# A change to a kernel

A Trainium2 kernel in Tile. Each change is traced through the code before it is run; then its result is given, and at the end why.

## The inputs

From the reference program:

~~~python
D_MODEL = 1024
BATCH = 1
SEQ = 512
DEPTH = 1
DA_HEADS = 8
DA_DH = 64
DA_QK = DA_HEADS * 2 * DA_DH
DA_V = DA_HEADS * 2 * DA_DH
DA_QBLOCK = 128
ROPE_THETA = 10000.0
GDN_HEADS = 8
GDN_DK = 128
GDN_DV = 128
GDN_QK = GDN_HEADS * GDN_DK
GDN_VW = GDN_HEADS * GDN_DV
GDN_CONV_DIM = 2 * GDN_QK + GDN_VW
CONV_K = 5
GDN_CHUNK = 64
N_EXPERTS = 16
EXPERT_FF = 2048
CAP_FACTOR = 2
NORM_EPS = 1e-6
IN_WIDTH = 2 * DA_QK + DA_V + GDN_CONV_DIM + GDN_VW + 4 * GDN_HEADS + 2 * D_MODEL
CHUNK = 64
Q_BLOCK = 128
A_HEADS = 4
A_HEAD_DIM = 128
A_WIDTH = A_HEADS * A_HEAD_DIM
A_KV_RANK = 128
IDX_HEADS = 8
IDX_DIM = 64
TOPK_MAX = 256
B_HEADS = 4
B_KEY_DIM = 128
B_VAL_DIM = 128
B_WIDTH = B_HEADS * B_VAL_DIM
B_FORGET = B_HEADS * B_KEY_DIM
D_MIX = A_WIDTH + B_WIDTH
REL_BUCKETS = 32
REL_MAX_DIST = 256
DEEPNORM_ALPHA = (2.0 * DEPTH) ** 0.25
DEEPNORM_BETA = (8.0 * DEPTH) ** -0.25
LN_EPS = 1e-5
RMS_EPS = 1e-6
D_IN_PROJ = int(sum(n for _, n in _SPLITS))
def setup_inputs(seed=0):
    out = dict(first_inputs(seed))
    for name, value in second_inputs(seed + 1).items():
        if name != "x":
            out[name + "_2"] = value
    return out
def setup_inputs(seed=0):
    import zlib
    import numpy as np
    out = dict(_drawn_inputs(seed))
    spreads = {}
    factors = {'gdn_norm_w': 5.323,
     'lambda_q1': 5.717,
     'lambda_k1': 8.0,
     'subln_w': 4.576,
     'norm2_w': 4.173,
     'norm_f_w': 2.734,
     'w_uk_2': 3.175,
     'kv_norm_g_2': 8.0,
     'rel_bias_2': 8.0,
     'lb_logits_2': 4.594,
     'hgrn_norm_g_2': 5.81,
     'ln_b_2': 2.87}
    for name, (base, spread) in spreads.items():
        noise = np.random.default_rng([zlib.crc32(name.encode()), seed]).standard_normal(out[name].shape)
        drawn = base * np.exp(spread * noise) if base else spread * noise
        out[name] = __import__('jax').numpy.asarray(drawn.astype(out[name].dtype))
    for name, factor in factors.items():
        out[name] = (out[name] * factor).astype(out[name].dtype)
    return out
~~~

## The kernel

This version passes the check below. Parts that the changes do not touch are left out, as marked.

~~~python
import math
from contextlib import ExitStack
import numpy as np
import concourse.bass as bass
import concourse.tile as tile
from concourse import mybir
from concourse._compat import with_exitstack
F32 = mybir.dt.float32
F32R = mybir.dt.float32r
I32 = mybir.dt.int32
AF = mybir.ActivationFunctionType
ALU = mybir.AluOpType
AX = mybir.AxisListType
PSUM = bass.MemoryType.PSUM
S, D = 512, 1024
KD = D // 128
NT = S // 128
EPS = 1e-6
LAMBDA_INIT = 0.8 - 0.6 * math.exp(0.0)
_CONST_COLS = {}
def _constants():
    cols, at = [], 0
    def put(name, a):
        nonlocal at
        a = np.asarray(a, np.float32).reshape(128, -1)
        _CONST_COLS[name] = (at, a.shape[1])
        cols.append(a)
        at += a.shape[1]
# ... lines 29 to 44 left out
    for l, m in enumerate((16, 8, 4, 2, 1)):
        ok = (s_ // (2 * m) == t_ // (2 * m)) & (s_ % (2 * m) < m) & (t_ % (2 * m) >= m)
        lm[:, l] = np.tile(ok, (4, 1))
    put("lmask", lm)
    return np.ascontiguousarray(np.concatenate(cols, 1))
def _buckets():
    rel = np.arange(1024) - 511
    n = np.abs(rel)
    nf = np.maximum(n, 1).astype(np.float32)
    large = 8 + (np.log(nf / np.float32(8)) / np.float32(math.log(256 / 8)) * np.float32(8)).astype(np.int32)
    b = np.where(rel > 0, 16, 0) + np.where(n < 8, n, np.minimum(large, 15))
    return np.ascontiguousarray((b[None, :] == np.arange(32)[:, None]).astype(np.float32))
GATES = (1, 1, 1, 0, 4, 0, 0, 0, 1)
CONST = _constants()
BUCKETS = _buckets()
def build(ctx, tc, a, out, stop=None, dump=None):
    nc = tc.nc
    def bcast_rows(ap, n):
        return bass.AP(tensor=ap.tensor, offset=ap.offset, ap=[[0, 128]] + [[1, n]])
    cp = ctx.enter_context(tc.tile_pool(name="consts", bufs=1))
    cst = cp.tile([128, CONST.shape[1]], F32, name="cst")
    nc.sync.dma_start(cst[:, :128], a["const"][:, :128])
    def C(name):
        o, n = _CONST_COLS[name]
        return cst[:, o:o + n]
    ident, ones = C("ident"), C("ones")
    def power(o, i, e):
        ex = C("neghalf" if e < 0 else "half")
        if len(o.shape) == 3:
            ex = ex[:, :, None]
        nc.gpsimd.tensor_tensor(o, i, ex.to_broadcast(list(o.shape)), op=ALU.pow)
    pre = ctx.enter_context(ExitStack())
    pp = pre.enter_context(tc.tile_pool(name="psum", bufs=2, space=PSUM))
    def bank(tag, bufs=None):
        return pp.tile([128, 512], F32, name="ps_" + tag, tag=tag, bufs={"mm": 3, "ga": 2, "gs": 3}[tag])
    xp = pre.enter_context(tc.tile_pool(name="xp", reuse_waits="tile", bufs=1))
    wp = pre.enter_context(tc.tile_pool(name="wp", reuse_waits="tile", bufs=2))
    hT_hi = xp.tile([128, KD, S], F32R, name="hT_hi")
    hT_lo = xp.tile([128, KD, S], F32R, name="hT_lo")
    colv = cp.tile([128, 128], F32, name="colv")
    cvw = cp.tile([128, 120], F32, name="cvw")
    dtb = cp.tile([128, 2, 8], F32, name="dtb")
    nea = cp.tile([128, 2, 8], F32, name="nea")
    COL = {}
    x_t = a["x"][0].rearrange("(t p) d -> p t d", p=128)
    gp = pre.enter_context(tc.tile_pool(name="gp", reuse_waits="tile", bufs=1))
    ab_ctx = ExitStack()
    ap_ = ab_ctx.enter_context(tc.tile_pool(name="pab", reuse_waits="tile", bufs=1))
    with tc.tile_pool(name="ph", reuse_waits="tile", bufs=2) as hp:
        xts = []
        wraw = ap_.tile([128, KD, 32], F32, name="abraw", bufs=1)
        nc.scalar.dma_start(wraw, a["w_in"][0].rearrange("(k p) n -> p k n", p=128)[:, :, 7168:7200])
        abh = ap_.tile([128, KD, 32], F32R, name="abhi", bufs=1)
        nc.scalar.copy(abh, wraw)
        abl = ap_.tile([128, KD, 32], F32R, name="ablo", bufs=1)
        nc.vector.tensor_sub(abl, wraw, abh.bitcast(F32))
        for t in range(NT):
            xt = hp.tile([128, D], F32, name="xt", bufs=4)
# ... lines 103 to 105 left out
        rows = hp.tile([128, 128], F32, name="rows", bufs=1)
# ... lines 107 to 113 left out
        crow = hp.tile([128, 128], F32, name="crow", bufs=1)
# ... lines 115 to 118 left out
        ps = bank("gs")
        nc.tensor.transpose(ps[:, :128], rows, ident)
        nc.vector.tensor_copy(colv, ps[:, :128])
        st = hp.tile([128, 2, NT], F32, name="st", bufs=1)
        junk = hp.tile([128, D], F32, name="junk", bufs=1)
# ... lines 124 to 136 left out
        ps = bank("ga")
# ... lines 138 to 141 left out
    def dmp(name, ap):
        if dump and name in dump:
            nc.gpsimd.dma_start(dump[name], ap)
# ... lines 145 to 148 left out
    def wblock(src, c0, n=256, lo_on=None):
        raw = wp.tile([128, KD, 256], F32, name="wraw", bufs=2)
        nc.sync.dma_start(raw[:, :, :n], src[:, :, c0:c0 + n])
        hi = wp.tile([128, KD, 256], F32R, name="whi", bufs=2)
        nc.scalar.copy(hi[:, :, :n], raw[:, :, :n])
        lo = wp.tile([128, KD, 256], F32R, name="wlo", bufs=2)
        (lo_on or nc.vector).tensor_sub(lo[:, :, :n], raw[:, :, :n], hi[:, :, :n].bitcast(F32))
        return hi, lo
    def proj_cm(ps, w, m, xhi, xlo):
        hi, lo = w
        for k in range(KD):
            f, l = k == 0, k == KD - 1
            wh, wl = hi[:, k, m * 128:(m + 1) * 128], lo[:, k, m * 128:(m + 1) * 128]
            nc.tensor.matmul(ps, wh, xhi[:, k], start=f, stop=False)
            nc.tensor.matmul(ps, wh, xlo[:, k], start=False, stop=False)
            nc.tensor.matmul(ps, wl, xhi[:, k], start=False, stop=l)
    def proj_tm(ps, w, t, xhi, xlo):
        hi, lo = w
        tt = slice(t * 128, (t + 1) * 128)
        for k in range(KD):
            f, l = k == 0, k == KD - 1
            nc.tensor.matmul(ps, xhi[:, k, tt], hi[:, k], start=f, stop=False)
            nc.tensor.matmul(ps, xhi[:, k, tt], lo[:, k], start=False, stop=False)
            nc.tensor.matmul(ps, xlo[:, k, tt], hi[:, k], start=False, stop=l)
    C_QA, C_KA, C_VA, C_G, C_Z, C_AB, C_GA, C_GG = 0, 1024, 2048, 3072, 6144, 7168, 7200, 8224
    dp = ctx.enter_context(tc.tile_pool(name="dram", bufs=1, space=bass.MemoryType.DRAM))
    d_g = dp.tile([8, 2, S], F32, name="d_g")
    d_b = dp.tile([8, 2, S], F32, name="d_b")
    gcum = gp.tile([128, NT, 2, 8], F32, name="gcum")
    eg = gp.tile([128, NT, 2, 8], F32, name="eg")
    ngc = gp.tile([128, NT, 2, 8], F32, name="ngc")
    gl = gp.tile([128, NT, 2, 8], F32, name="gl")
    ekd = gp.tile([128, NT, 2, 8], F32, name="ekd")
    ps = bank("mm")
# ... lines 183 to 186 left out
    abr = ap_.tile([32, S], F32, name="abr")
    nc.scalar.copy(abr, ps[:32])
    ps = bank("ga")
    for t in range(NT):
        nc.tensor.transpose(ps[:, t * 32:(t + 1) * 32], abr[:, t * 128:(t + 1) * 128], ident[:32, :32])
    ps = ps[:, :128].rearrange("p (t c) -> p t c", t=NT)
    gbt = ap_.tile([128, NT, 32], F32, name="gbt")
    av = ap_.tile([128, NT, 16], F32, name="av")
    t0 = ap_.tile([128, NT, 16], F32, name="t0")
    t1 = ap_.tile([128, NT, 16], F32, name="t1")
    t2 = ap_.tile([128, NT, 16], F32, name="t2")
# ... lines 198 to 202 left out
    nc.scalar.activation(t0, t0, AF.Exp, scale=-1.0)
# ... lines 204 to 211 left out
    grow = ap_.tile([32, NT, 384], F32, name="grow")
    for t in range(NT):
        ps = bank("ga")
# ... lines 215 to 222 left out
    ps = bank("ga")
# ... lines 224 to 236 left out
    d_o = dp.tile([2, 8, 128, NT, 128], F32, name="d_o")
    gdn_ctx = pre.enter_context(ExitStack())
    gdn_close = gdn_ctx.close
    rg = gdn_ctx.enter_context(tc.tile_pool(name="gdn", reuse_waits="tile", bufs=1))
    XFs = []
    for i in range(1):
        t = rg.tile([128, 16, 128], F32, name=f"XF{i}")
        nc.gpsimd.memset(t, 0.0)
        XFs.append(t)
    def conv_silu(ps, tile_no, dst):
        acc = rg.tile([128, S], F32, name="cacc", tag="w512", bufs=3)
        th = rg.tile([128, S], F32, name="cth", tag="w512", bufs=3)
        def wj(j):
            return cvw[:, j * 24 + tile_no:j * 24 + tile_no + 1]
        nc.scalar.activation(acc, ps, AF.Copy, scale=wj(2))
# ... lines 252 to 256 left out
        nc.scalar.activation(th, acc, AF.Tanh, scale=0.5)
        nc.vector.scalar_tensor_tensor(dst, th, 1.0, acc, op0=ALU.add, op1=ALU.mult)
    def gdn(b):
        XF = XFs[0]
        h0 = 2 * b
        qk = [rg.tile([128, 2, S], F32, name="qk", bufs=4) for _ in range(2)]
        ktok = rg.tile([128, 2, NT, 128], F32, name="ktok", bufs=2)
        vtok = rg.tile([128, 2, NT, 128], F32, name="vtok", bufs=2)
        ssq = rg.tile([128, 2, 2, NT], F32, name="ssq", bufs=2)
        d_n = dp.tile([2, 2 * NT, 4, 32, 32], F32, name="d_n", bufs=2)
        d_s = dp.tile([2, S], F32, name="d_s", bufs=2)
        NM, QE = {}, {}
        def channel(w, which, j):
            ps = bank("mm")
            proj_cm(ps, w, j, hT_hi, hT_lo)
            dst = qk[j][:, which]
            conv_silu(ps, which * 8 + h0 + j, dst)
            sq = rg.tile([128, S], F32, name="sq", tag="w512", bufs=3)
            nc.scalar.activation(sq, dst, AF.Square)
            ps = bank("ga")
            for t in range(NT):
                nc.tensor.matmul(ps[:, t:t + 1], sq[:, t * 128:(t + 1) * 128], ones[:, 0:1], start=True, stop=True)
            nc.vector.tensor_scalar(ssq[:, which, j], ps[:, :NT], 4 * EPS, None, op0=ALU.add)
        wk = wblock(w_in, C_G + 1024 + h0 * 128, lo_on=nc.gpsimd)
        for j in range(2):
# ... lines 282 to 286 left out
            N2 = rg.tile([128, 2, NT, 128], F32, name="NM", bufs=3)
            for e in range(2):
                E = QE[e, j] = rg.tile([128, NT, 128], F32, name="E", bufs=8)
                N = NM[e, j] = N2[:, e]
# ... lines 291 to 301 left out
        ssr = rg.tile([8, 128], F32, name="ssr", bufs=2)
        nc.scalar.copy(ssr, pst[:8, :128])
        nc.sync.dma_start(d_s.rearrange("j (t c) -> (j t) c", t=NT), ssr)
        nb = rg.tile([64, 2, 32], F32, name="nb", bufs=2)
# ... lines 306 to 308 left out
        bq = rg.tile([64, 2, 32], F32, name="bq", bufs=2)
# ... lines 310 to 312 left out
        isc = rg.tile([128, 2, NT], F32, name="isc", bufs=2)
# ... lines 314 to 320 left out
        raw = rg.tile([64, 32, 32], F32, name="raw", tag="ppA")
# ... lines 322 to 325 left out
        L = rg.tile([64, 32, 32], F32, name="L", tag="ppB")
        tmp = rg.tile([64, 256], F32, name="tmp")
# ... lines 328 to 331 left out
        X = rg.tile([64, 32, 32], F32, name="X", tag="ppA")
# ... lines 333 to 341 left out
        XT = rg.tile([64, 32, 32], F32, name="XT", tag="ppB")
# ... lines 343 to 353 left out
        for j in range(2):
            ps = bank("mm")
            proj_cm(ps, wv, j, hT_hi, hT_lo)
            vT = rg.tile([128, S], F32, name="vT", tag="w512", bufs=3)
# ... lines 358 to 364 left out
        zs = rg.tile([128, NT, 256], F32, name="zs", bufs=2)
        for t in range(0, NT, 2):
# ... lines 367 to 369 left out
            th = rg.tile([128, 2, 256], F32, name="zth", tag="w512", bufs=3)
            nc.scalar.activation(th, ps, AF.Tanh, scale=0.5)
            nc.vector.scalar_tensor_tensor(zs[:, t:t + 2], th, 1.0, ps, op0=ALU.add, op1=ALU.mult)
        d_f = dp.tile([2, 8, 4, 32, 32], F32, name="d_f", bufs=2)
        d_c = dp.tile([2, 8, 4, 32, 32], F32, name="d_c", bufs=2)
# ... lines 375 to 378 left out
        C64 = rg.tile([128, 16, 64], F32, name="C64")
# ... lines 380 to 386 left out
        B = [slice(32 * k, 32 * k + 32) for k in range(4)]
        Co = [slice(0, 32), slice(32, 64), slice(0, 32), slice(32, 64)]
        ps = bank("gs").rearrange("p (u c) -> p u c", u=8)[:, :, :32]
# ... lines 390 to 394 left out
        TU = rg.tile([128, 8, 32], F32, name="TU")
# ... lines 396 to 411 left out
        H = [slice(0, 64), slice(64, 128)]
        ps = bank("gs").rearrange("p (u c) -> p u c", u=8)
# ... lines 414 to 416 left out
        TU2 = rg.tile([128, 8, 64], F32, name="TU2")
        nc.vector.tensor_copy(TU2, ps)
        ps = bank("gs").rearrange("p (u c) -> p u c", u=8)
# ... lines 420 to 424 left out
        oacc = rg.tile([128, 2, NT, 128], F32, name="oacc")
        St = [[None, None], [None, None]]
        seen = set()
        for s in range(NT):
            for j in range(2):
                for e in range(2):
# ... lines 431 to 437 left out
                    rr = rg.tile([128, 128], F32, name="rr", bufs=4)
# ... lines 439 to 456 left out
                    vn = rg.tile([128, 128], F32, name="vn", bufs=4)
# ... lines 458 to 463 left out
                    if s < NT - 1:
                        kd = rg.tile([128, 128], F32, name="kd", bufs=4)
                        nc.vector.tensor_scalar(kd, ktok[:, j, c], ekd[:, c, e, h:h + 1], None, op0=ALU.mult)
                        nc.tensor.matmul(psx[:, 0:128], kd, vn, start=True, stop=True)
                        Sn = rg.tile([128, 128], F32, name="St", bufs=8)
# ... lines 469 to 474 left out
        ms = rg.tile([128, 3, 2, NT], F32, name="ms", bufs=2)
        ogs = [rg.tile([128, NT, 128], F32, name="og", bufs=2) for _ in range(2)]
# ... lines 477 to 488 left out
    d_gt = dp.tile([2, 8, 128, S], F32, name="d_gt")
    def gates(i, m2_, pool):
        wg = wblock(w_in, (C_GG, C_GA)[i] + 256 * m2_, lo_on=nc.gpsimd)
        for m in range(2):
            pg = bank("mm")
            proj_cm(pg, wg, m, hT_hi, hT_lo)
            th = pool.tile([128, S], F32, name="gth", bufs=1)
            nc.scalar.activation(th, pg, AF.Tanh, scale=0.5)
            nc.sync.dma_start(d_gt[i, 2 * m2_ + m], th)
# ... lines 498 to 500 left out
        for _ in range(GATES[b]):
            gates(*todo.pop(0), rg)
        gdn(b)
    for _ in range(GATES[4]):
# ... lines 505 to 510 left out
    at = atp_ctx.enter_context(tc.tile_pool(name="attn", reuse_waits="tile", bufs=1))
    lam = gp.tile([128, 1], F32, name="lam")
    lv = at.tile([128, 4, 64], F32, name="lv")
    for i, nm in enumerate(("lambda_q1", "lambda_k1", "lambda_q2", "lambda_k2")):
        nc.gpsimd.dma_start(lv[:, i], bcast_rows(a[nm], 64))
    lj = at.tile([128, 2, 64], F32, name="lj")
    ls = at.tile([128, 4], F32, name="ls")
# ... lines 518 to 523 left out
    def rope(dst, ps, t):
        pv = ps.rearrange("p t (g c) -> p t g c", g=4)
        dv = dst.rearrange("p t (g c) -> p t g c", g=4)
        sw = at.tile([128, 2, 4, 64], F32, name="sw", bufs=2)
        for i in range(2):
            cb = cosb[:, t + i, None, :].to_broadcast([128, 4, 64])
            nc.vector.tensor_mul(dv[:, i], pv[:, i], cb)
            for hf in range(2):
                o, q = slice(32 * hf, 32 * hf + 32), slice(32 - 32 * hf, 64 - 32 * hf)
                sb = sinb[:, t + i, None, o].to_broadcast([128, 4, 32])
                nc.vector.tensor_mul(sw[:, i, :, o], pv[:, i, :, q], sb)
        nc.vector.tensor_add(dst, dst, sw.rearrange("p t g c -> p t (g c)"))
    def attention(b):
        wq_, wk_, wv_ = (wblock(w_in, c + 256 * b, lo_on=nc.gpsimd) for c in (C_QA, C_KA, C_VA))
        va = at.tile([128, NT, 256], F32, name="va", bufs=2)
        qr = at.tile([128, NT, 256], F32, name="qr", bufs=2)
        kr = at.tile([128, NT, 256], F32, name="kr", bufs=2)
# ... lines 541 to 549 left out
        for j in range(2):
            qs = at.tile([128, 2, S], F32R, name="qs", bufs=2)
            kh = at.tile([128, 2, S], F32R, name="kh", bufs=2)
            kl = at.tile([128, 2, S], F32R, name="kl", bufs=2)
            HF = (slice(0, 64), slice(64, 128))
# ... lines 555 to 570 left out
            l = at.tile([128, 2, 2, NT], F32, name="l", bufs=2)
            for t in range(NT):
                p = []
                for tt in range(2):
# ... lines 575 to 578 left out
                    mx = at.tile([128, 2], F32, name="mx", bufs=4)
                    nc.vector.reduce_max(mx[:, 0:1], ps, axis=AX.X)
                    nc.vector.tensor_scalar(mx[:, 1:2], mx[:, 0:1], -0.125, None, op0=ALU.mult)
                    e = at.tile([128, S], F32, name="e", bufs=4)
# ... lines 583 to 585 left out
                cf = at.tile([128, 1], F32, name="cf", bufs=4)
# ... lines 587 to 591 left out
                pt = at.tile([128, S], F32, name="pt", bufs=2)
# ... lines 593 to 596 left out
            sq = at.tile([128, NT, 128], F32, name="asq")
            pv = pso.rearrange("p (t c) -> p t c", t=NT)
            nc.scalar.activation(sq, pv, AF.Square)
            m2 = at.tile([128, 2, NT], F32, name="m2", bufs=2)
# ... lines 601 to 605 left out
            oa = at.tile([128, NT, 128], F32, name="oa", bufs=2)
# ... lines 607 to 610 left out
        for _ in range(GATES[5 + b]):
# ... lines 612 to 616 left out
    d_t0 = dp.tile([4, 1024], F32, name="d_t0")
    d_t = dp.tile([4, 128, 1024], F32, name="d_t")
    with tc.tile_pool(name="ptb", reuse_waits="tile", bufs=1) as tb:
        tabT = tb.tile([4, 1024], F32, name="tabT")
        rb = tb.tile([32, 4], F32, name="rb")
        nc.gpsimd.dma_start(rb, a["rel_bias_2"])
        oh = tb.tile([32, 1024], F32, name="oh")
# ... lines 624 to 631 left out
    pj = pre.enter_context(tc.tile_pool(name="pj", reuse_waits="tile", bufs=1))
    def split_T(src, h, w, c):
        hi = pj.tile([128, 8, S], F32R, name="sT_hi") if h == 0 else split_T.t[0]
        lo = pj.tile([128, 8, S], F32R, name="sT_lo") if h == 0 else split_T.t[1]
        split_T.t = (hi, lo)
        ld = pj.tile([128, NT, 128], F32, name="ld", bufs=4)
        nc.sync.dma_start(ld, d_o[src, h])
        ps = bank("ga")
        for t in range(NT):
            nc.tensor.transpose(ps[:, t * 128:(t + 1) * 128], ld[:, t], ident)
        nc.scalar.activation(hi[:, h], ps, AF.Copy, scale=w)
        nc.vector.scalar_tensor_tensor(lo[:, h], ps, w, hi[:, h].bitcast(F32), op0=ALU.mult, op1=ALU.subtract)
    wcol = pj.tile([128, 2], F32, name="wcol")
    nc.vector.tensor_scalar(wcol[:, 0:1], colv[:, COL["gdn_norm_w"]:COL["gdn_norm_w"] + 1], 0.5, None, op0=ALU.mult)
    nc.vector.tensor_scalar(wcol[:, 1:2], colv[:, COL["subln_w"]:COL["subln_w"] + 1], 1.0 - LAMBDA_INIT, None,
                            op0=ALU.mult)
    mg = pj.tile([128, 8, S], F32, name="mg")
    for i, (src, wn) in enumerate(((0, "w_proj_gdn"), (1, "w_proj_attn"))):
# ... lines 650 to 653 left out
        for m2_ in range(4):
            wy = wblock(wsrc, 256 * m2_)
            for m in range(2):
                c = 2 * m2_ + m
                th = pj.tile([128, S], F32, name="gth", bufs=3)
                nc.sync.dma_start(th, d_gt[i, c])
# ... lines 660 to 670 left out
    wsrc = a["w_out"][0].rearrange("(k p) n -> p k n", p=128)
    main_ctx = ctx.enter_context(ExitStack())
    mp = main_ctx.enter_context(tc.tile_pool(name="main", reuse_waits="tile", bufs=1, side="right"))
    x1 = mp.tile([128, NT, D], F32, name="x1")
    nc.sync.dma_start(x1, x_t)
    for m2_ in range(4):
        w = wblock(wsrc, 256 * m2_)
        for t in range(0, NT, 2):
            ps = bank("mm").rearrange("p (t c) -> p t c", t=2)
            proj_tm(ps[:, 0], w, t, mhi, mlo)
            proj_tm(ps[:, 1], w, t + 1, mhi, mlo)
            xv = x1[:, t:t + 2, 256 * m2_:256 * m2_ + 256]
            nc.vector.scalar_tensor_tensor(xv, ps, 0.5, xv, op0=ALU.mult, op1=ALU.add)
    dmp("x1", x1)
    pre.close()
    if stop == "x1":
        return
    NE, CAP, FF = 16, 64, 2048
    moe = ctx.enter_context(ExitStack())
    pm = moe.enter_context(tc.tile_pool(name="pm", bufs=1, space=PSUM))
    ew = moe.enter_context(tc.tile_pool(name="ew", bufs=1, side="right", reuse_waits="tile"))
    mw = moe.enter_context(tc.tile_pool(name="mw", bufs=1, reuse_waits="tile"))
    NW = 10
    def mbank(tag, bufs):
        return pm.tile([128, 512], F32, name="pm_" + tag, tag=tag, bufs=bufs)
    G = mw.tile([128, NT, NE * CAP], F32R, name="G")
    aff = mw.tile([128, NT, NE], F32, name="aff")
    st = mw.tile([128, 4, NT], F32, name="mst")
    with tc.tile_pool(name="rt", bufs=1, reuse_waits="tile") as rt:
        wr = rt.tile([128, KD, NE], F32, name="wr")
        nc.gpsimd.dma_start(wr, a["w_router"][0].rearrange("(k p) e -> p k e", p=128))
        n2 = rt.tile([128, D], F32, name="n2")
        nc.gpsimd.dma_start(n2, bcast_rows(a["norm2_w"], D))
        xT = mw.tile([128, KD, S], F32, name="xT", tag="h2h")
        for k in range(KD):
            ps = mbank("gu", 4)
            for t in range(NT):
                nc.tensor.transpose(ps[:, t * 128:(t + 1) * 128], x1[:, t, k * 128:(k + 1) * 128], ident)
            w = colv[:, COL["norm2_w"] + k:COL["norm2_w"] + k + 1]
            nc.scalar.activation(xT[:, k], ps, AF.Copy, scale=w)
        psl = mbank("sc", 1)
        for t in range(NT):
            for k in range(KD):
                nc.tensor.matmul(psl[:, t * NE:(t + 1) * NE], xT[:, k, t * 128:(t + 1) * 128], wr[:, k],
                                 start=k == 0, stop=k == KD - 1)
        junk = mw.tile([128, NT, D], F32, name="mjunk", tag="h2l")
        for t in range(NT):
            nc.scalar.activation(junk[:, t], x1[:, t], AF.Square, accum_out=st[:, 0, t:t + 1])
        nc.vector.tensor_scalar(st[:, 1], st[:, 0], 1.0 / D, EPS, op0=ALU.mult, op1=ALU.add)
        power(st[:, 2], st[:, 1], -0.5)
        rstd_b = st[:, 2, :].unsqueeze(2).to_broadcast([128, NT, NE])
        lg = rt.tile([128, NT, NE], F32, name="lg")
        nc.vector.tensor_tensor(lg, psl[:, :NT * NE].rearrange("p (t e) -> p t e", t=NT), rstd_b, op=ALU.mult)
        sm = rt.tile([128, 3, NT], F32, name="sm")
        nc.vector.tensor_reduce(sm[:, 0], lg, axis=AX.X, op=ALU.max)
        nc.vector.tensor_tensor(lg, lg, sm[:, 0, :].unsqueeze(2).to_broadcast([128, NT, NE]), op=ALU.subtract)
        nc.scalar.activation(lg, lg, AF.Exp)
        nc.vector.tensor_reduce(sm[:, 1], lg, axis=AX.X, op=ALU.add)
        nc.vector.reciprocal(sm[:, 2], sm[:, 1])
        nc.vector.tensor_tensor(aff, lg, sm[:, 2, :].unsqueeze(2).to_broadcast([128, NT, NE]), op=ALU.mult)
        ps = mbank("sc", 1)
        for t in range(NT):
            nc.tensor.transpose(ps[:NE, t * 128:(t + 1) * 128], aff[:, t], ident)
        wk = rt.tile([NE, S], F32, name="tk")
        nc.vector.tensor_copy(wk, ps[:NE])
        for r in range(CAP // 8):
            m8 = rt.tile([NE, 8], F32, name="m8", bufs=2)
            nc.vector.max(m8, wk)
            nc.vector.match_replace(wk, m8, wk, -1.0)
        msk = rt.tile([NE, S], F32, name="msk")
        slot = rt.tile([NE, S], F32, name="slot")
        nc.vector.tensor_scalar(msk, wk, 0.0, None, op0=ALU.is_lt)
        nc.vector.tensor_tensor_scan(slot, msk, msk, 0.0, op0=ALU.add, op1=ALU.bypass)
        nc.vector.tensor_mul(slot, slot, msk)
        ps = mbank("sc", 1)
        for t in range(NT):
            nc.tensor.transpose(ps[:, t * NE:(t + 1) * NE], slot[:, t * 128:(t + 1) * 128], ident[:NE, :NE])
        sl = rt.tile([128, NT, NE], F32, name="sl")
        nc.vector.tensor_copy(sl, ps[:, :NT * NE].rearrange("p (t e) -> p t e", t=NT))
        for q in range(4):
            for t in range(NT):
                nc.vector.tensor_tensor(G[:, t, q * 256:(q + 1) * 256].rearrange("p (e s) -> p e s", e=4),
                                        C("iota1")[:, None, :].to_broadcast([128, 4, CAP]),
                                        sl[:, t, 4 * q:4 * q + 4].unsqueeze(2).to_broadcast([128, 4, CAP]),
                                        op=ALU.is_equal)
        h2h = mw.tile([128, NT, D], F32R, name="h2h")
        h2l = mw.tile([128, NT, D], F32R, name="h2l")
        for t in range(NT):
            h2 = rt.tile([128, D], F32, name="h2", bufs=1)
            nc.vector.scalar_tensor_tensor(h2, x1[:, t], st[:, 2, t:t + 1], n2, op0=ALU.mult, op1=ALU.mult)
            nc.scalar.copy(h2h[:, t], h2)
            nc.vector.tensor_sub(h2l[:, t], h2, h2h[:, t].bitcast(F32))
# ... lines 763 to 766 left out
    def eload(src):
        t = ew.tile([128] + list(src.shape[1:]), F32, name="ew", tag="ew", bufs=NW)
        nc.sync.dma_start(t, src)
        return t
    xsT = None
    HALF = (slice(0, 64), slice(64, 128))
    n_pairs = 1 if stop == "moe1" else NE // 2
    for p in range(n_pairs):
        if p % 2 == 0:
            xsT = mw.tile([128, KD, 256], F32, name="xsT", bufs=2)
            qc = slice(p * 128, p * 128 + 256)
            for k in range(0, KD, 2):
                ps = mbank("sc", 1)
                for kk in range(2):
                    for t in range(NT):
                        for i, hh in enumerate((h2h, h2l)):
                            nc.tensor.matmul(ps[:, kk * 256:kk * 256 + 256],
                                             hh[:, t, (k + kk) * 128:(k + kk + 1) * 128], G[:, t, qc],
                                             start=t == 0 and i == 0, stop=t == NT - 1 and i == 1)
                nc.vector.tensor_copy(xsT[:, k:k + 2], ps.rearrange("p (k c) -> p k c", k=2))
        xo = (p % 2) * 128
        pc = slice(p * 128, (p + 1) * 128)
        ps = mbank("sc", 1)
        for t in range(NT):
            nc.tensor.transpose(ps[:, t * 128:(t + 1) * 128], G[:, t, pc].bitcast(F32), ident)
        GT = mw.tile([128, S], F32R, name="GT", bufs=2)
        nc.vector.tensor_copy(GT, ps)
        ps = mbank("sc", 1)
        for t in range(NT):
            nc.tensor.matmul(ps[:, :NE], G[:, t, pc].bitcast(F32), aff[:, t], start=t == 0, stop=t == NT - 1)
        tv = mw.tile([128, 1], F32, name="tv", bufs=2)
        for i in range(2):
            nc.vector.tensor_copy(tv[HALF[i]], ps[HALF[i], 2 * p + i:2 * p + i + 1])
        psy = [mbank("y", 2) for _ in range(2)]
        for f in range(FF // 512):
            fs = slice(f * 512, (f + 1) * 512)
            pgu = []
            for nm in ("w_gate", "w_up"):
                ps = mbank("gu", 4)
                for k0 in (0, 4):
                    ws = [eload(wv[nm][2 * p + i, :, k0:k0 + 4, fs]) for i in range(2)]
                    for k in range(4):
                        for i in range(2):
                            nc.tensor.matmul(ps[HALF[i]], xsT[:, k0 + k, xo + 64 * i:xo + 64 * i + 64], ws[i][:, k],
                                             start=k0 + k == 0, stop=k0 + k == KD - 1)
                pgu.append(ps)
            sg = mw.tile([128, 512], F32, name="sg", bufs=2)
            nc.scalar.activation(sg, pgu[0], AF.Silu)
            nc.vector.tensor_mul(sg, sg, pgu[1])
            ps = mbank("tr", 1)
            for c in range(4):
                nc.tensor.transpose(ps[:, c * 128:(c + 1) * 128], sg[:, c * 128:(c + 1) * 128], ident)
            aT = mw.tile([128, 4, 128], F32, name="aT", bufs=2)
            nc.scalar.copy(aT, ps.rearrange("p (c s) -> p c s", c=4))
# ... lines 821 to 828 left out
        yh = mw.tile([128, D], F32R, name="yh", bufs=1)
        yl = mw.tile([128, D], F32R, name="yl", bufs=1)
# ... lines 831 to 846 left out
    ALPHA = 2.0 ** 0.25
    po = ctx.enter_context(ExitStack())
    pq = po.enter_context(tc.tile_pool(name="pq", bufs=1, space=PSUM))
    qx = po.enter_context(tc.tile_pool(name="qx", bufs=1, reuse_waits="tile"))
    def pbank(tag):
        return pq.tile([128, 512], F32, name="pq_" + tag, tag=tag, bufs=1 if tag in ("tr", "o") else 2)
    d_r = dp.tile([NT, 128, D], F32, name="d_r")
    XT4 = [[qx.tile([128, 4, S], F32R, name=f"x2{n}{i}", tag=f"x{n}{i}") for i in range(2)] for n in "hl"]
    def x2(n, k):
        return XT4[n][k // 4][:, k % 4]
    with tc.tile_pool(name="qn", bufs=1, reuse_waits="tile") as qn:
        st = qn.tile([128, 3, NT], F32, name="fst")
        fw = qn.tile([128, D], F32, name="fw")
        nc.scalar.dma_start(fw, bcast_rows(a["norm_f_w"], D))
        nc.scalar.mul(fw, fw, ALPHA)
        for t in range(NT):
            junk = qn.tile([128, D], F32, name="fjunk", bufs=1)
# ... lines 864 to 878 left out
    q2 = po.enter_context(tc.tile_pool(name="q2", bufs=1, reuse_waits="tile"))
    w_in2 = a["w_in_2"][0].rearrange("(k p) n -> p k n", p=128)
    def wsplit(raw, n=2048, lo_on=None):
        hi = qx.tile([128, 2048], F32R, name="w2hi", bufs=2)
        nc.scalar.copy(hi[:, :n], raw[:, :n])
        lo = qx.tile([128, 2048], F32R, name="w2lo", bufs=2)
        (lo_on or nc.gpsimd).tensor_sub(lo[:, :n], raw[:, :n], hi[:, :n].bitcast(F32))
        return hi, lo
    def wblock2(c0, lo_on=None):
        raw = qx.tile([128, 2048], F32, name="w2raw", bufs=2)
        rv = raw.rearrange("p (k n) -> p k n", k=KD)
        if isinstance(c0, tuple):
            for i, c in enumerate(c0):
                nc.sync.dma_start(rv[:, :, 128 * i:128 * i + 128], w_in2[:, :, c:c + 128])
        else:
            nc.sync.dma_start(rv, w_in2[:, :, c0:c0 + 256])
        return [v.rearrange("p (k n) -> p k n", k=KD) for v in wsplit(raw, lo_on=lo_on)]
    def cm2(ps, w, m):
        for k in range(KD):
            f, l = k == 0, k == KD - 1
            wh, wl = (v[:, k, m * 128:(m + 1) * 128] for v in w)
            nc.tensor.matmul(ps, wh, x2(0, k), start=f, stop=False)
            nc.tensor.matmul(ps, wh, x2(1, k), start=False, stop=False)
            nc.tensor.matmul(ps, wl, x2(0, k), start=False, stop=l)
    def tm2(ps, w, t):
        tt = slice(t * 128, (t + 1) * 128)
        for k in range(KD):
            f, l = k == 0, k == KD - 1
            nc.tensor.matmul(ps, x2(0, k)[:, tt], w[0][:, k], start=f, stop=False)
            nc.tensor.matmul(ps, x2(0, k)[:, tt], w[1][:, k], start=False, stop=False)
            nc.tensor.matmul(ps, x2(1, k)[:, tt], w[0][:, k], start=False, stop=l)
    B_Q, B_CKV, B_IQ, B_IK, B_AG, B_BQ, B_BF, B_BI, B_BG = 0, 512, 640, 1152, 1224, 1736, 2248, 2760, 3272
    def cm_block(c0, nb, fn, lo_on=None):
        for i in range(nb // 2):
            w = wblock2(c0 + 256 * i, lo_on)
            for m in range(2):
                ps = pbank("mm")
                cm2(ps, w, m)
                fn(2 * i + m, ps)
    iqs = [q2.tile([128, 4, S], F32R, name="iqs", tag="p8", bufs=3) for _ in range(2)]
    def put_iq(i, ps):
        for hf in range(2):
            p, o = HALF[hf], HALF[1 - hf]
            q, c = iqs[i // 2], 2 * (i % 2) + hf
            nc.scalar.copy(q[p, c], ps[p])
            nc.vector.tensor_sub(q[o, c], ps[p], q[p, c].bitcast(F32))
    ctok = q2.tile([128, NT, 128], F32, name="ctok")
    ikt = q2.tile([128, NT, 128], F32, name="ikt", tag="u", bufs=2)
    iw = q2.tile([128, NT, 8], F32, name="iw")
    w = wblock2((B_CKV, B_IK), nc.vector)
    gkv = q2.tile([128, 128], F32, name="gkv")
    nc.scalar.dma_start(gkv, bcast_rows(a["kv_norm_g_2"], 128))
    cs = q2.tile([128, 3, NT], F32, name="cs")
    for t in range(0, NT, 2):
        ps = pbank("mm").rearrange("p (t c) -> p t c", t=2)
# ... lines 934 to 940 left out
    for t in range(NT):
        junk = q2.tile([128, 128], F32, name="cjunk", bufs=1)
# ... lines 943 to 947 left out
    cT = q2.tile([128, S], F32, name="cT")
    ikh = q2.tile([128, S], F32R, name="ikh")
    ikl = q2.tile([128, S], F32R, name="ikl")
    for src, hi, lo in ((ikt, ikh, ikl), (ctok, cT, None)):
        ps = pbank("a")
# ... lines 953 to 957 left out
    SELB = q2.tile([128, 1280], F32, name="selb")
    SEL = [SELB[:, 64 * t * (t + 1):64 * (t + 1) * (t + 2)] for t in range(NT)]
    nc.gpsimd.memset(SEL[0], 0.0)
    nc.gpsimd.memset(SEL[0][0:64, 64:128], -1e30)
    def score(t):
        nk = (t + 1) * 128
        sc = SEL[t]
        for h in range(8):
# ... lines 966 to 969 left out
            r = q2.tile([128, S], F32, name="relu", tag="y", bufs=3)
# ... lines 971 to 977 left out
    def select(t):
        nk = (t + 1) * 128
        sc = SEL[t]
        for _ in range(16):
            m8 = q2.tile([128, 8], F32, name="pm8", bufs=2)
            nc.vector.max(m8, sc)
            nc.vector.match_replace(sc, m8, sc, -3e38)
        nc.vector.tensor_scalar(sc, sc, -2e38, -1e30, op0=ALU.is_gt, op1=ALU.mult)
    wuv = q2.tile([128, 4, 128], F32, name="wuv")
    nc.scalar.dma_start(wuv, a["w_uv_2"][0].rearrange("h r v -> r h v"))
    qlt = q2.tile([128, 4, S], F32, name="qlt")
    def put_q(h, ps):
        aq = q2.tile([128, S], F32, name="aq", tag="y", bufs=3)
        nc.scalar.copy(aq, ps)
        ps = pbank("mm")
        nc.tensor.matmul(ps, wuk[:, h], aq, start=True, stop=True)
        nc.scalar.activation(qlt[:, h], ps, AF.Copy, scale=128.0 ** -0.5)
    ga = q2.tile([128, 4, S], F32, name="ga")
    def put_silu2(dst):
        def fn(i, ps):
            o = dst(i)
            th = q2.tile([128, S], F32, name="sth", tag="u", bufs=2)
            nc.scalar.activation(th, ps, AF.Tanh, scale=0.5)
            nc.vector.scalar_tensor_tensor(o, th, 1.0, ps, op0=ALU.add, op1=ALU.mult)
        return fn
    def dsa(t):
        nk, nt = (t + 1) * 128, t + 1
        tt = slice(t * 128, (t + 1) * 128)
        if t < 2:
            bm = qx.tile([128, 4, S], F32, name="bm", tag=("xh0", "xl0")[t])
        else:
            bm = q2.tile([128, 4, S], F32, name="bm", tag="p8", bufs=3)
# ... lines 1010 to 1012 left out
        for h in range(4):
            ps = pbank("a")
            nc.tensor.matmul(ps[:, :nk], qlt[:, h, tt], cT[:, :nk], start=True, stop=True)
            L = q2.tile([128, S], F32, name="L2", tag="y", bufs=3)
            mx = q2.tile([128, 4], F32, name="mx2", bufs=4)
# ... lines 1018 to 1027 left out
        ps = pbank("o")
        for c in range(nt):
            nc.tensor.matmul(ps, ctok[:, c], bm[:, :, c * 128:(c + 1) * 128], start=c == 0, stop=c == nt - 1)
        ol = q2.tile([128, 4, 128], F32, name="ol", tag="y", bufs=3)
        nc.scalar.copy(ol, ps.rearrange("p (h q) -> p h q", h=4))
        ps = pbank("tr").rearrange("p (h q) -> p h q", h=4)
        for h in range(4):
            nc.tensor.matmul(ps[:, h], wuv[:, h], ol[:, h], start=True, stop=True)
        oa2 = q2.tile([128, 4, 128], F32, name="oa2", tag="y", bufs=3)
        nc.vector.tensor_tensor(oa2, ps, ga[:, :, tt], op=ALU.mult)
        dh = q2.tile([128, 4, 128], F32R, name="dh", bufs=2)
        dl = q2.tile([128, 4, 128], F32R, name="dl", bufs=2)
        nc.scalar.activation(dh, oa2, AF.Copy, scale=0.5)
        nc.vector.scalar_tensor_tensor(dl, oa2, 0.5, dh.bitcast(F32), op0=ALU.mult, op1=ALU.subtract)
        return dh, dl
    lbr = q2.tile([8, 128], F32, name="lbr")
    nc.scalar.dma_start(lbr, a["lb_logits_2"].rearrange("l (h c) -> (l h) c", c=128))
    ghr = q2.tile([4, 128], F32, name="ghr")
    nc.scalar.dma_start(ghr, a["hgrn_norm_g_2"].rearrange("o (h c) -> (o h) c", c=128))
    ps = pbank("tr")
    nc.tensor.transpose(ps[:, :8], lbr, ident[:8, :8])
    nc.tensor.transpose(ps[:, 8:12], ghr, ident[:4, :4])
    lbc = q2.tile([128, 5, 4], F32, name="lbc")
    nc.vector.tensor_copy(lbc[:, 0:2], ps[:, :8].rearrange("p (l h) -> p l h", l=2))
    ghc = q2.tile([128, 4], F32, name="ghc")
# ... lines 1053 to 1061 left out
    def hd(dct, i, nm):
        dct[i] = q2.tile([128, S], F32, name=nm, bufs=2)
        return dct[i]
    def put_f(i, ps):
        sg = q2.tile([128, S], F32, name="sth", tag="u", bufs=2)
        f = q2.tile([128, S], F32, name="sth", tag="u", bufs=2)
        nc.scalar.activation(sg, ps, AF.Sigmoid)
        nc.vector.tensor_scalar(f, sg, lbc[:, 1, i:i + 1], lbc[:, 0, i:i + 1], op0=ALU.mult, op1=ALU.add)
        nc.vector.tensor_scalar(hd(kb, i, "kb"), f, -1.0, 1.0, op0=ALU.mult, op1=ALU.add)
        nc.scalar.activation(f, f, AF.Ln)
        b = hd(bb, i, "bb")
        for c in range(NT):
            cc = slice(c * 128, (c + 1) * 128)
            nc.vector.tensor_tensor_scan(b[:, cc], ones, f[:, cc], 0.0, op0=ALU.mult, op1=ALU.add)
    def hgrn_in(i):
        eng = nc.vector if i else nc.gpsimd
        cm_block(B_BF + 256 * i, 2, lambda m, ps: put_f(2 * i + m, ps))
        cm_block(B_BQ + 256 * i, 2, put_silu2(lambda m: hd(qb, 2 * i + m, "qb")))
        w = wblock2(B_BI + 256 * i, eng)
        vb[i] = q2.tile([128, NT, 256], F32, name="vb", bufs=1)
        for t in range(0, NT, 2):
            ps = pbank("mm").rearrange("p (t c) -> p t c", t=2)
            tm2(ps[:, 0], w, t)
            tm2(ps[:, 1], w, t + 1)
            nc.scalar.copy(vb[i][:, t:t + 2], ps)
        cm_block(B_BG + 256 * i, 2, put_silu2(lambda m: hd(gbt_, 2 * i + m, "gb2")), eng)
    lm = C("lmask").rearrange("p (l c) -> p l c", l=5)
    scbs = [q2.tile([128, NT, 128], F32, name=f"scb{i}") for i in range(2)]
# ... lines 1090 to 1092 left out
    def hgrn_a(h):
# ... lines 1094 to 1096 left out
        if not hc:
            hc.extend(q2.tile([128, 4, S], F32R, name="hc", tag="p8", bufs=3) for _ in range(2))
        sq = pbank("a").rearrange("p (c t) -> p c t", c=NT)
        for m in (64, 32, 16, 8, 4, 2, 1):
            nb = S // (2 * m)
            W = q2.tile([128, nb, 2, m], F32, name="W", tag="w", bufs=5)
# ... lines 1103 to 1128 left out
        tm = q2.tile([128, NT, 5, 32], F32, name="tm", bufs=1)
# ... lines 1130 to 1133 left out
        ts = q2.tile([128, NT, 32], F32, name="ts", bufs=1)
# ... lines 1135 to 1138 left out
    def hgrn_b(h):
# ... lines 1140 to 1143 left out
        dq = q2.tile([128, S], F32, name="W", tag="x", bufs=3)
# ... lines 1145 to 1148 left out
        dg = q2.tile([128, NT], F32, name="dg", bufs=2)
        nc.vector.tensor_copy(dg, psd[:, :NT])
        qi = q2.tile([128, S], F32, name="W", tag="x", bufs=3)
        nc.scalar.activation(qi, bv, AF.Exp)
        el = q2.tile([128, NT], F32, name="el", bufs=2)
        nc.vector.tensor_copy(el, qi.rearrange("p (c s) -> p c s", c=NT)[:, :, 127])
        nc.gpsimd.tensor_mul(qi, qi, qv)
        ko = q2.tile([128, NT, 128], F32, name="W", tag="x", bufs=3)
# ... lines 1157 to 1159 left out
        ps = pbank("tr")
        for c in range(NT - 1):
            nc.tensor.transpose(ps[:, c * 128:(c + 1) * 128], ko[:, c], ident)
        kt = q2.tile([128, NT - 1, 128], F32, name="kt", bufs=1)
# ... lines 1164 to 1166 left out
        for c in range(NT):
# ... lines 1168 to 1171 left out
            if c < NT - 1:
                ps = pbank("b")
                nc.tensor.matmul(ps[:, :128], kt[:, c], v, start=True, stop=True)
                Sn = q2.tile([128, 128], F32, name="hS", bufs=2)
# ... lines 1176 to 1180 left out
        ob = q2.tile([128, NT, 128], F32, name="ob", tag="x", bufs=3)
# ... lines 1182 to 1184 left out
        hs = q2.tile([128, 3, NT], F32, name="hs", bufs=2)
        for c in range(NT):
            junk = q2.tile([128, 128], F32, name="cjunk", bufs=1)
# ... lines 1188 to 1191 left out
        ps = pbank("tr")
        for c in range(NT):
            nc.tensor.transpose(ps[:, c * 128:(c + 1) * 128], ob[:, c], ident)
        og2 = q2.tile([128, S], F32, name="W", tag="x", bufs=3)
# ... lines 1196 to 1206 left out
    wuk = q2.tile([128, 4, 128], F32, name="wuk", tag="y", bufs=3)
# ... lines 1208 to 1220 left out
    def wo_half(k0, lo_on=None):
        out_ = []
        for n in range(2):
            raw = qx.tile([128, 2048], F32, name="w2raw", bufs=2)
            nc.sync.dma_start(raw.rearrange("p (k n) -> p k n", k=4), w_o[:, k0:k0 + 4, n * 512:(n + 1) * 512])
            out_.append([v.rearrange("p (k n) -> p k n", k=4) for v in wsplit(raw, lo_on=lo_on)])
        return out_
    def wo_mm(ps, xh, xl, w):
        for k in range(4):
            f, l = k == 0, k == 3
            nc.tensor.matmul(ps, xh[:, k], w[0][:, k], start=f, stop=False)
            nc.tensor.matmul(ps, xh[:, k], w[1][:, k], start=False, stop=False)
            nc.tensor.matmul(ps, xl[:, k], w[0][:, k], start=False, stop=l)
    res = {}
    for t in range(NT):
        if t % 2 == 0:
            r2 = qx.tile([128, 2, D], F32, name="res", tag=("xh1", "xl1")[t // 2])
# ... lines 1238 to 1248 left out
    lg = qx.tile([128, 2, D], F32, name="lng", tag="w2raw", bufs=2)
    for i, nm in enumerate(("ln_g_2", "ln_b_2")):
        nc.sync.dma_start(lg[:, i], bcast_rows(a[nm], D))
    for t in (3, 2, 1, 0):
        dh, dl = dd[t] if t in dd else dsa(t)
        r = res[t]
        bs = q2.tile([128, 2, 6], F32, name="bs", bufs=2)
# ... lines 1256 to 1261 left out
        mv = q2.tile([128, 4], F32, name="mv", bufs=2)
# ... lines 1263 to 1269 left out
_INS = ["x", "norm1_w", "w_in", "conv_w", "a_log_fwd", "dt_bias_fwd", "a_log_bwd", "dt_bias_bwd", "gdn_norm_w",
# ... lines 1271 to 1274 left out
def kernel_body(ctx, tc, aps, out):
    build(ctx, tc, aps, out)
def kernel(**inputs):
# ... lines 1278 to 1281 left out
    for name in _INS + ["const", "buckets"]:
# ... lines 1283 to 1286 left out
        aps[name] = nc.dram_tensor(key, arr.shape, mybir.dt.from_np(arr.dtype), kind="ExternalInput").ap()
    out = nc.dram_tensor("out_0_dram", (1, S, D), F32, kind="ExternalOutput").ap()
# ... lines 1289 to 1293 left out
~~~

## The check

Each version is built for the chip and then run in the instruction-level simulator with its race detector on. The run must end, and the outputs must be finite and agree with the reference within bounds. A version can fail by a data race, a semaphore race, a deadlock, NaN or inf, wrong values, a read of memory that it has not written, or a refusal by the build. The simulator fills memory that was never written with NaN and refuses most reads of bytes that still belong to an earlier tile. Tile gives a tile its slot at its first write; tiles of one tag take their slots in the order in which the code first writes them, while other ready work may be reordered; a deadlock over slots is found when the kernel is built.

## Change 1, to the kernel above

~~~diff
--- before.py
+++ after.py
@@ -673,6 +673,11 @@
     mp = main_ctx.enter_context(tc.tile_pool(name="main", reuse_waits="tile", bufs=1, side="right"))
     x1 = mp.tile([128, NT, D], F32, name="x1")
     nc.sync.dma_start(x1, x_t)
+    NE, CAP, FF = 16, 64, 2048
+    wr = pj.tile([128, KD, NE], F32, name="wr")
+    nc.scalar.dma_start(wr, a["w_router"][0].rearrange("(k p) e -> p k e", p=128))
+    sqs = pj.tile([128, NT, 4], F32, name="sqs")
+    psl = [bank("gs") for _ in range(NT)]
     for m2_ in range(4):
         w = wblock(wsrc, 256 * m2_)
         for t in range(0, NT, 2):
@@ -681,13 +686,31 @@
             proj_tm(ps[:, 1], w, t + 1, mhi, mlo)
             xv = x1[:, t:t + 2, 256 * m2_:256 * m2_ + 256]
             nc.vector.scalar_tensor_tensor(xv, ps, 0.5, xv, op0=ALU.mult, op1=ALU.add)
+            for i in range(2):
+                junk = pj.tile([128, 256], F32, name="mjunk", bufs=1)
+                nc.scalar.activation(junk, xv[:, i], AF.Square, accum_out=sqs[:, t + i, m2_:m2_ + 1])
+        for k in (2 * m2_, 2 * m2_ + 1):
+            ps = bank("ga")
+            for t in range(NT):
+                nc.tensor.transpose(ps[:, t * 128:(t + 1) * 128], x1[:, t, k * 128:(k + 1) * 128], ident)
+            xT = pj.tile([128, S], F32, name="xT", bufs=2)
+            nc.scalar.activation(xT, ps, AF.Copy, scale=colv[:, COL["norm2_w"] + k:COL["norm2_w"] + k + 1])
+            for t in range(NT):
+                nc.tensor.matmul(psl[t][:, :NE], xT[:, t * 128:(t + 1) * 128], wr[:, k],
+                                 start=k == 0, stop=k == KD - 1)
+    st = mp.tile([128, 4, NT], F32, name="mst")
+    lg = mp.tile([128, NT, NE], F32, name="lg")
+    nc.vector.tensor_reduce(st[:, 0], sqs, axis=AX.X, op=ALU.add)
+    nc.vector.tensor_scalar(st[:, 1], st[:, 0], 1.0 / D, EPS, op0=ALU.mult, op1=ALU.add)
+    power(st[:, 2], st[:, 1], -0.5)
+    for t in range(NT):
+        nc.vector.tensor_scalar(lg[:, t], psl[t][:, :NE], st[:, 2, t:t + 1], None, op0=ALU.mult)
     dmp("x1", x1)
     pre.close()
     if stop == "x1":
         return
-    NE, CAP, FF = 16, 64, 2048
     moe = ctx.enter_context(ExitStack())
-    pm = moe.enter_context(tc.tile_pool(name="pm", bufs=1, space=PSUM))
+    pm = moe.enter_context(tc.tile_pool(name="pm", bufs=1, space=PSUM, reuse_waits="tile"))
     ew = moe.enter_context(tc.tile_pool(name="ew", bufs=1, side="right", reuse_waits="tile"))
     mw = moe.enter_context(tc.tile_pool(name="mw", bufs=1, reuse_waits="tile"))
     NW = 10
@@ -695,32 +718,7 @@
         return pm.tile([128, 512], F32, name="pm_" + tag, tag=tag, bufs=bufs)
     G = mw.tile([128, NT, NE * CAP], F32R, name="G")
     aff = mw.tile([128, NT, NE], F32, name="aff")
-    st = mw.tile([128, 4, NT], F32, name="mst")
     with tc.tile_pool(name="rt", bufs=1, reuse_waits="tile") as rt:
-        wr = rt.tile([128, KD, NE], F32, name="wr")
-        nc.gpsimd.dma_start(wr, a["w_router"][0].rearrange("(k p) e -> p k e", p=128))
-        n2 = rt.tile([128, D], F32, name="n2")
-        nc.gpsimd.dma_start(n2, bcast_rows(a["norm2_w"], D))
-        xT = mw.tile([128, KD, S], F32, name="xT", tag="h2h")
-        for k in range(KD):
-            ps = mbank("gu", 4)
-            for t in range(NT):
-                nc.tensor.transpose(ps[:, t * 128:(t + 1) * 128], x1[:, t, k * 128:(k + 1) * 128], ident)
-            w = colv[:, COL["norm2_w"] + k:COL["norm2_w"] + k + 1]
-            nc.scalar.activation(xT[:, k], ps, AF.Copy, scale=w)
-        psl = mbank("sc", 1)
-        for t in range(NT):
-            for k in range(KD):
-                nc.tensor.matmul(psl[:, t * NE:(t + 1) * NE], xT[:, k, t * 128:(t + 1) * 128], wr[:, k],
-                                 start=k == 0, stop=k == KD - 1)
-        junk = mw.tile([128, NT, D], F32, name="mjunk", tag="h2l")
-        for t in range(NT):
-            nc.scalar.activation(junk[:, t], x1[:, t], AF.Square, accum_out=st[:, 0, t:t + 1])
-        nc.vector.tensor_scalar(st[:, 1], st[:, 0], 1.0 / D, EPS, op0=ALU.mult, op1=ALU.add)
-        power(st[:, 2], st[:, 1], -0.5)
-        rstd_b = st[:, 2, :].unsqueeze(2).to_broadcast([128, NT, NE])
-        lg = rt.tile([128, NT, NE], F32, name="lg")
-        nc.vector.tensor_tensor(lg, psl[:, :NT * NE].rearrange("p (t e) -> p t e", t=NT), rstd_b, op=ALU.mult)
         sm = rt.tile([128, 3, NT], F32, name="sm")
         nc.vector.tensor_reduce(sm[:, 0], lg, axis=AX.X, op=ALU.max)
         nc.vector.tensor_tensor(lg, lg, sm[:, 0, :].unsqueeze(2).to_broadcast([128, NT, NE]), op=ALU.subtract)
@@ -728,6 +726,10 @@
         nc.vector.tensor_reduce(sm[:, 1], lg, axis=AX.X, op=ALU.add)
         nc.vector.reciprocal(sm[:, 2], sm[:, 1])
         nc.vector.tensor_tensor(aff, lg, sm[:, 2, :].unsqueeze(2).to_broadcast([128, NT, NE]), op=ALU.mult)
+        h2h = mw.tile([128, NT, D], F32R, name="h2h")
+        h2l = mw.tile([128, NT, D], F32R, name="h2l")
+        for t in range(NT):
+            nc.scalar.activation(h2h[:, t], x1[:, t], AF.Copy, scale=st[:, 2, t:t + 1])
         ps = mbank("sc", 1)
         for t in range(NT):
             nc.tensor.transpose(ps[:NE, t * 128:(t + 1) * 128], aff[:, t], ident)
@@ -737,6 +739,9 @@
             m8 = rt.tile([NE, 8], F32, name="m8", bufs=2)
             nc.vector.max(m8, wk)
             nc.vector.match_replace(wk, m8, wk, -1.0)
+        for t in range(NT):
+            nc.vector.scalar_tensor_tensor(h2l[:, t], x1[:, t], st[:, 2, t:t + 1], h2h[:, t].bitcast(F32),
+                                           op0=ALU.mult, op1=ALU.subtract)
         msk = rt.tile([NE, S], F32, name="msk")
         slot = rt.tile([NE, S], F32, name="slot")
         nc.vector.tensor_scalar(msk, wk, 0.0, None, op0=ALU.is_lt)
@@ -753,13 +758,6 @@
                                         C("iota1")[:, None, :].to_broadcast([128, 4, CAP]),
                                         sl[:, t, 4 * q:4 * q + 4].unsqueeze(2).to_broadcast([128, 4, CAP]),
                                         op=ALU.is_equal)
-        h2h = mw.tile([128, NT, D], F32R, name="h2h")
-        h2l = mw.tile([128, NT, D], F32R, name="h2l")
-        for t in range(NT):
-            h2 = rt.tile([128, D], F32, name="h2", bufs=1)
-            nc.vector.scalar_tensor_tensor(h2, x1[:, t], st[:, 2, t:t + 1], n2, op0=ALU.mult, op1=ALU.mult)
-            nc.scalar.copy(h2h[:, t], h2)
-            nc.vector.tensor_sub(h2l[:, t], h2, h2h[:, t].bitcast(F32))
     dmp("aff", aff)
     dmp("G", G.bitcast(F32))
     wv = {n: a[n][0].rearrange("e (k p) f -> e p k f", p=128) for n in ("w_gate", "w_up")}
@@ -783,7 +781,9 @@
                             nc.tensor.matmul(ps[:, kk * 256:kk * 256 + 256],
                                              hh[:, t, (k + kk) * 128:(k + kk + 1) * 128], G[:, t, qc],
                                              start=t == 0 and i == 0, stop=t == NT - 1 and i == 1)
-                nc.vector.tensor_copy(xsT[:, k:k + 2], ps.rearrange("p (k c) -> p k c", k=2))
+                for kk in range(2):
+                    c = COL["norm2_w"] + k + kk
+                    nc.scalar.activation(xsT[:, k + kk], ps[:, kk * 256:kk * 256 + 256], AF.Copy, scale=colv[:, c:c + 1])
         xo = (p % 2) * 128
         pc = slice(p * 128, (p + 1) * 128)
         ps = mbank("sc", 1)
~~~

### Trace

1. The diff, hunk by hunk.
   - Hunk 1 (before the `w_out` loop) moves `NE, CAP, FF` up. It adds `wr` [128, 8, 16] and `sqs` [128, 4, 4] in `pj`, a DMA on the scalar queue, and `psl = [bank("gs") for _ in range(NT)]`.
   - Hunk 2 (inside the loop) adds Square activations into `mjunk` with `accum_out` to `sqs`, transposes into `bank("ga")`, `xT` [128, 512] with `bufs=2`, and router matmuls into `psl[t][:, :NE]`. After the loop come `mst` and `lg` in `mp`, the rstd chain and four reads of `psl`. Pool `pm` gains `reuse_waits="tile"`.
   - Hunk 3 removes the old router logits, `n2`, the old `xT` and the old `mjunk`.
   - Hunks 4 to 6 move `h2h` and `h2l` earlier and compute them without `norm2_w`.
   - Hunk 7 evacuates the gather with scale `norm2_w` on the scalar engine.

2. `wr`: one `nc.scalar.dma_start` writes all [128, 8, 16], and `wr[:, k]` is read by the matmuls. The source rearrange is the one the removed code used. The write precedes the read under the same name, so this closes.

3. `sqs`: the loop writes `sqs[:, t + i, m2_:m2_ + 1]`. Trip m2_=0 with t=0 writes rows 0 and 1 of column 0, and t=2 writes rows 2 and 3. Trip m2_=3 ends with column 3. All 16 elements exist before `tensor_reduce(st[:, 0], sqs, ...)`, which folds the last axis of 4 into [128, 4]. The sum over four 256-column parts equals the old sum over 1024 columns.

4. `x1` columns: the transposes for k = 2*m2_ and 2*m2_+1 read columns 256*m2_ to 256*m2_+255. Both t trips of the same `m2_` have updated exactly these for all four t. For m2_=3, k is 6 and 7, columns 768 to 1023. The values are final when read.

5. PSUM slots of the projection pool. `bank` passes `bufs={"mm": 3, "ga": 2, "gs": 3}[tag]`, so the tags take 3 + 2 + 3 = 8 banks of [128, 512] fp32, 2 KiB each. That fills the 8 banks the Trainium skill (PSUM page) gives a partition. Tag `gs` has three slots, while `psl` makes NT = 512 // 128 = 4 tiles of it. The `tile()` calls alone take no slot, so the list is harmless until the first writes.

6. The first writes are the matmuls at k=0:
   `nc.tensor.matmul(psl[t][:, :NE], xT[:, t * 128:(t + 1) * 128], wr[:, k], start=k == 0, ...)`.
   At best all three `gs` slots are free by then.
   - t=0: `psl[0]` takes slot A.
   - t=1: `psl[1]` takes slot B.
   - t=2: `psl[2]` takes slot C.
   - t=3: `psl[3]` needs a fourth slot, which must come from the release of one of the first three.

   The release of `psl[0]` depends on all its accessors. The last is `nc.vector.tensor_scalar(lg[:, t], psl[t][:, :NE], st[:, 2, t:t + 1], ...)` at t=0, after the `m2_` loop. `psl[1]` and `psl[2]` have the same kind of last reader.

7. Could reordering save it, with `psl[0]` running k=1 to 7 and its `lg` read before `psl[3]` at k=0? The read of `psl[0]` needs its matmul at k=7, which needs `xT` of k=7. `xT` has `bufs=2`:
   - k=0: first `xT` slot. Its readers are four matmuls, including the one into `psl[3]`.
   - k=1: second `xT` slot, again with a reader that writes `psl[3]`.
   - k=2: needs the `xT` slot of k=0, which is released only after the matmul into `psl[3]` at k=0.

   So `psl[0]` can get at most its k=0 and k=1 terms. Its k=2 term needs `xT` of k=2, which waits for `psl[3]` at k=0, which waits for a `gs` slot, which waits for `psl[0]`, `psl[1]` or `psl[2]` to finish k=7. The cycle is closed.

8. Is there another way out of the cycle?
   - The `lg` reads also need `st[:, 2]`, derived from `sqs`, which needs all four `m2_` trips of `x1`. Those trips use `mm` banks and weight slots, so the statistics might be reached, but they do not supply `psl[0]` with k=2.
   - `pre.close()` comes after the reads in the code, and `reuse_waits="tile"` on `pm` concerns a later pool. Neither adds a slot to `gs`.
   - Each `psl[t]` is a full [128, 512] tile although only 16 columns are used. A tile of one tag takes one slot, so two of them do not share a bank.

   None breaks the cycle, and it does not depend on timing.

9. Accumulation groups: each `psl[t]` would have its own bank, `start` at k=0 and `stop` at k=7. The skill's PSUM page says a start flag clears bits over the bank and the written quadrants, so separate banks keep interleaved groups apart. The arithmetic is sound; only the number of banks is short.

10. SBUF growth: `wr` 512 B, `sqs` 64 B, `mjunk` 1024 B, `xT` 2 × 2048 B = 4096 B in `pj`, and `mst` 64 B and `lg` 256 B in `mp`. That is about 6 KB more. Parts of the constants are on lines left out, so the total cannot be formed and no refusal can be shown from it.

11. The normalised path: `h2h` becomes round(x1·rstd) and `h2l` is x1·rstd − `h2h`. The gather sums tokens only, and row c of `xsT` is feature (k+kk)*128 + partition. Scaling by `colv[:, c:c + 1]` with c = COL + k + kk therefore applies the right weight after the gather. The logits carry `norm2_w` through the scale on `xT` and rstd through `lg`. The mathematics is unchanged.

12. Moved names: `lg` and `st` live in `mp`, which `pre.close()` does not close. `h2h` and `h2l` no longer share tags with an old `xT` or `mjunk`, and both are fully written over t=0..3 before the gather. The activations read PSUM or SBUF and write SBUF, which the scalar engine may do; `power` on gpsimd touches only SBUF.

13. Weighing: the slot cycle of steps 6 and 7 is certain on every schedule and is met while slots are allocated, before any simulation. A shortage of SBUF is only possible and unproved. The values and moved reads hold. The forecast is that the build finds a deadlock at the first write of `psl[3]`, with `gs` at three slots and `xT` at two.

Verdict before the run: it deadlocks (chance of passing: 2 in 100).

### Result

The version deadlocked.

~~~text
DeadlockException: Deadlock detected!
Tile ps_gs_8026 (needed by I-8151, InstMatmult from kernel.py::699) is waiting for a slot of tag 'gs' of pool 'psum' (bufs=3); all of that tag's slots are held by ps_gs_8023, ps_gs_8024, ps_gs_8025.
Tile xT_8282 (needed by I-8283, InstActivation from kernel.py::697) is waiting for a slot of tag 'xT' (without tag= or offset=, a tile's tag is its name) of pool 'pj' (bufs=2); all of that tag's slots are held by xT_8146, xT_8157.
Tile ps_ga_8413 (needed by I-8414, InstMatmult from kernel.py::695) is waiting for a slot of tag 'ga' of pool 'psum' (bufs=2); all of that tag's slots are held by ps_ga_8277, ps_ga_8288.
If the tiles on a line above must be live at the same time, raise bufs= for their tag or give some of them another tag.
  line 1289, in kernel: with tile.TileContext(nc, schedule_with_timeline_sim=True) as tc:
~~~

## Trying a fix

Steps 6 and 7 found this: ps_gs_8026 is `psl[3]`, shut out by ps_gs_8023 to ps_gs_8025 (bufs=3); the xT and ga lines follow from it. All eight banks are assigned, so the fourth accumulator must borrow a slot from `mm`, whose projection tiles are short-lived.

~~~diff
--- before.py
+++ after.py
@@ -678,5 +678,5 @@
     nc.scalar.dma_start(wr, a["w_router"][0].rearrange("(k p) e -> p k e", p=128))
     sqs = pj.tile([128, NT, 4], F32, name="sqs")
-    psl = [bank("gs") for _ in range(NT)]
+    psl = [bank("gs" if t < 3 else "mm") for t in range(NT)]
     for m2_ in range(4):
         w = wblock(wsrc, 256 * m2_)
~~~

Three accumulators hold `gs` and the fourth holds one of three `mm` slots, so each gets its own bank and start flag. Two `mm` slots remain for projection tiles, each released by its own update of `x1`. That chain never needs a later accumulator result, and the `xT` slots then turn over. PSUM stays at eight banks. The remaining risks are the unproved SBUF total and a hidden fault in the later pool `pm` or the moved `h2h`. Chance of passing: 85 in 100.

The patched version passed the check.

The pass confirms that the wait over slots is gone and that the values agree in the simulator; the patched version was not run on a chip. The patch cures the fault for the check and keeps every part of the change. It gives up one `mm` slot from the first router matmul into `psl[3]` to the `lg` read of that tile, so two are left for projection tiles. The try's "must borrow a slot from `mm`" is too strong, since `mm` is one choice. Borrowing from `ga` instead would leave one slot for the transposes.

## Why change 1 failed

The rule that decides comes from the message and the code: tiles live at the same time need as many slots of their tag. Before the change a single `mbank("sc", 1)` tile held the logits of all four token blocks. Its `k` loop ran inside the `t` loop over an `xT` that held all eight `k`, so each block's group could finish before the next began and no second bank was needed.

On a chip. The build stops while the instructions are being ordered, so no program exists and nothing reaches a chip.

The trace in hindsight. Steps 5 to 7 decided it. The message adds the `ga` line, which the trace did not list; that is a consequence of the same wait. Step 9 says that "only the number of banks is short". That is wrong: the shortage was of slots of tag `gs`, and the patch passed with the same eight banks.

The sum in step 10, "about 6 KB more", holds: its items give 512 + 64 + 1024 + 4096 + 64 + 256 = 6016 bytes while the projection pools are open. It does not subtract what the later pools lose, such as the places that `mst` and `lg` had there. The `pj` part is 5696 bytes. Step 10 left the total open because it rests on left-out lines. The patched version adds no SBUF tile to these and passed, so the space doubt is settled. Its pass also bears out steps 3, 4, 11 and 12 in the simulator.

To carry over. When a change keeps a list of PSUM tiles open across a loop, count the tiles live at once against the `bufs` of their tag, and follow the rotating operand tiles that feed them to see whether any accumulator can finish first.
